# A change to a kernel

A Trainium2 kernel in raw Bass. Each change is traced through the code before it is run; then its result is given, and at the end why.

## The inputs

From the reference program:

~~~python
D_MODEL = 2048
BATCH = 1
SEQ = 1024
DEPTH = 1
D_MIX = D_MODEL
D_CONV = D_MIX // 2
CONV_GROUPS = 8
CONV_WIDTH = 31
D_SSD = D_MIX - D_CONV
SSD_HEAD_DIM = 64
SSD_HEADS = D_SSD // SSD_HEAD_DIM
SSD_GROUPS = 2
SSD_STATE = 128
SSD_CONV_WIDTH = 4
SSD_CHUNK = 128
SSD_XBC = D_SSD + 2 * SSD_GROUPS * SSD_STATE
D_IN_TOTAL = 2 * D_CONV + D_SSD + SSD_XBC + SSD_HEADS
N_EXPERTS = 32
N_EXPERT_GROUPS = 8
EXPERTS_PER_GROUP = N_EXPERTS // N_EXPERT_GROUPS
TOP_K = 2
D_EXPERT = 512
MOE_BLOCK = 128
EPS = 1e-6
kernel_name = "hymba_conformer_ssd_grouped_moe_adaln"
_drawn_inputs = setup_inputs
def setup_inputs(seed: int = 0) -> dict:
    key = jax.random.key(seed)
    ks = jax.random.split(key, 26)
    f32 = jnp.float32
    n = lambda k, s, sc: jax.random.normal(k, s, f32) * sc
    gn = SSD_GROUPS * SSD_STATE
    dt0 = jnp.exp(jax.random.uniform(ks[13], (DEPTH, SSD_HEADS), f32)
                  * (np.log(0.1) - np.log(1e-3)) + np.log(1e-3))
    return {
        "x": n(ks[0], (BATCH, SEQ, D_MODEL), 1.0),
        "c": n(ks[1], (BATCH, D_MODEL), 1.0),
        "w_mod": n(ks[2], (DEPTH, D_MODEL, 6 * D_MODEL), 0.5 * D_MODEL ** -0.5),
        "b_mod": n(ks[3], (DEPTH, 6 * D_MODEL), 0.02),
        "norm1_w": 1.0 + n(ks[4], (DEPTH, D_MODEL), 0.02),
        "w_in": n(ks[5], (DEPTH, D_MODEL, D_IN_TOTAL), D_MODEL ** -0.5),
        "conv_dw_w": n(ks[6], (DEPTH, CONV_WIDTH, D_CONV), CONV_WIDTH ** -0.5),
        "conv_dw_b": n(ks[7], (DEPTH, D_CONV), 0.02),
        "conv_ln_w": 1.0 + n(ks[8], (DEPTH, D_CONV), 0.02),
        "conv_ln_b": n(ks[9], (DEPTH, D_CONV), 0.02),
        "ssd_conv_w": n(ks[10], (DEPTH, SSD_CONV_WIDTH, SSD_XBC), SSD_CONV_WIDTH ** -0.5),
        "ssd_conv_b": n(ks[11], (DEPTH, SSD_XBC), 0.02),
        "a_log": jnp.log(jax.random.uniform(ks[12], (DEPTH, SSD_HEADS), f32, 1.0, 16.0)),
        "dt_bias": dt0 + jnp.log(-jnp.expm1(-dt0)),
        "d_skip": 1.0 + n(ks[14], (DEPTH, SSD_HEADS), 0.02),
        "ssd_norm_w": 1.0 + n(ks[15], (DEPTH, D_SSD), 0.02),
        "w_out": n(ks[16], (DEPTH, D_MIX, D_MODEL), D_MIX ** -0.5),
        "norm2_w": 1.0 + n(ks[17], (DEPTH, D_MODEL), 0.02),
        "w_router": n(ks[18], (D_MODEL, N_EXPERTS), D_MODEL ** -0.5),
        "router_bias": n(ks[19], (N_EXPERTS,), 0.01),
        "w_gate": n(ks[20], (DEPTH, N_EXPERTS, D_MODEL, D_EXPERT), D_MODEL ** -0.5),
        "w_up": n(ks[21], (DEPTH, N_EXPERTS, D_MODEL, D_EXPERT), D_MODEL ** -0.5),
        "w_down": n(ks[22], (DEPTH, N_EXPERTS, D_EXPERT, D_MODEL), D_EXPERT ** -0.5),
        "final_norm_w": 1.0 + n(ks[23], (D_MODEL,), 0.02),
    }
def setup_inputs(seed=0):
    import zlib
    import numpy as np
    out = dict(_drawn_inputs(seed))
    spreads = {}
    factors = {'norm1_w': 3.723,
     'conv_dw_b': 13.842,
     'conv_ln_w': 21.635,
     'conv_ln_b': 23.286,
     'ssd_conv_b': 10.229,
     'd_skip': 51.264,
     'ssd_norm_w': 18.681,
     'final_norm_w': 8.13,
     'norm2_w': 4.422}
    for name, (base, spread) in spreads.items():
        noise = np.random.default_rng([zlib.crc32(name.encode()), seed]).standard_normal(out[name].shape)
        drawn = base * np.exp(spread * noise) if base else spread * noise
        out[name] = __import__('jax').numpy.asarray(drawn.astype(out[name].dtype))
    for name, factor in factors.items():
        out[name] = (out[name] * factor).astype(out[name].dtype)
    return out
~~~

## The kernel

This version passes the check below. Parts that the changes do not touch are left out, as marked.

~~~python
from contextlib import ExitStack
import numpy as np
import concourse.bass as bass
from concourse import mybir
F32 = mybir.dt.float32
U32 = mybir.dt.uint32
I32 = mybir.dt.int32
F32R = mybir.dt.float32r
ALU = mybir.AluOpType
ACT = mybir.ActivationFunctionType
X = mybir.AxisListType.X
ds = bass.ds
P = 128
# ... lines 14 to 16 left out
TT = SEQ // P
DC = 1024
DS = 1024
CT = DC // P
# ... lines 21 to 40 left out
    def __init__(self, eng, sem, base=0):
        self.eng, self.sem, self.base, self.n = eng, sem, base, 0
# ... lines 43 to 46 left out
def hybrid_layer(nc, x, c, w_mod, b_mod, norm1_w, w_in, conv_dw_w, conv_dw_b, conv_ln_w, conv_ln_b,
# ... lines 48 to 54 left out
    ycv_d = scratch("ycv_d", (CT, P, SEQ))
    zs_d = scratch("zs_d", (CT, P, SEQ))
# ... lines 57 to 68 left out
    def sem(name):
        assert name not in sems
        sems[name] = nc.alloc_semaphore(name=name)
        return sems[name]
# ... lines 73 to 82 left out
    with top:
        ps = top.enter_context(nc.psum_tensor("ps", [P, 8 * 512], F32))
# ... lines 85 to 105 left out
        NA, NB = CT, XT // 3
        EARLY, LATE, CHUNKS = 5, 6, 7
        MOD_COLS = (2 * D, 4 * D, 3 * D, 5 * D)
        with ExitStack() as st:
# ... lines 110 to 116 left out
            wm2 = sb(st, "wm2", [P, 2, 1024])
# ... lines 118 to 193 left out
            def mod_slot(r):
                if r < EARLY * NA:
                    return r % 2, r // 2
                m = (r - EARLY * NA) % 3
                return m, (r - EARLY * NA) // 3 + (EARLY * NA // 2 if m < 2 else 0)
# ... lines 199 to 201 left out
            def late_rows(n):
                a = EARLY * NA + LATE * n + max(0, min(n, 9) - 3)
# ... lines 204 to 231 left out
                    eng.wait_ge(s_xtr, 4 * j + q + 1)
                    at = xt_bank(4 * j + q)
                    copy(hT[:, 4 * q:4 * q + 4, j * P:(j + 1) * P],
                         ps[:, at:at + 512].rearrange("p (a b) -> p a b", b=P)).then_inc(done, 1)
            ys_at = [h_at + 1152]
            def over(name, shape, dt=F32, size=4):
                t = nc.alloc_sbuf_tensor_at(name, shape, dt, offset=ys_at[0])
                ys_at[0] += (int(np.prod(shape[1:])) * size + 31) // 32 * 32
                return t
            ys_off = ys_at[0]
            wro_at = (u_at + 31) // 32 * 32
            wraw_o = nc.alloc_sbuf_tensor_at("wraw_o", [P, 3, 512], F32, offset=wro_at)
            wo_v = w_out.rearrange("(t p) n -> p t n", p=P)
            s_wo = [nc.alloc_semaphore(name=f"w_out_loaded{q}") for q in range(3)]
# ... lines 246 to 252 stand in the diff
            xdd = over("xdd", [P, H, HD])
            btok = over("btok", [P, 2, 2, P])
            hst = over("hst", [P, H, HD])
            snrow = over("snrow", [P, DS])
            diagd = over("diagd", [P, CT, P])
            ysj = over("ysj", [P, 512], mybir.dt.bfloat16, 2)
            yssq = over("yssq", [P, TT, 2])
            ystd = over("ystd", [P, TT, 2])
            yrs = over("yrs", [P, TT, 2])
            yt = over("yt", [P, 2, DS])
            yn = over("yn", [P, 2, DS])
            assert ys_at[0] <= dd_at
            css, ecs, elast, decs = dx[6], dx[7], dx[0], dx[1]
            BANK_Y, BANK_O, BANK_X, BANK_C, BANK_T = 0, 1024, 2048, 3072, 3584
# ... lines 267 to 272 stand in the diff
                                                   sem("y_off_done"), sem("states_done"), sem("y_transposed"))
            s_yd, s_bt, s_rel, s_ee, s_ysq, s_sd2, s_hi = (sem("y_diag_done"), sem("b_token_ready"), sem("decay_clipped"),
                                                           sem("decay_ready"), sem("y_squared"), sem("y_std"), sem("y_rounded"))
            s_a, s_b, s_hst, s_ysm, s_xd, s_xdd, s_yz, s_cbm, s_m, s_rs, s_yn, s_lo = (
                sem("y_off_scaled"), sem("state_decayed"), sem("state_updated"), sem("y_summed"), sem("xd_ready"),
                sem("xdd_ready"), sem("y_gated"), sem("cb_masked"), sem("m_ready"), sem("y_rstd"), sem("y_normed"), sem("y_split"))
            def heads(a):
                return a.rearrange("p (h d) -> p h d", d=HD)
            def per_head(a, j):
                return a[:, j, :, None].broadcast_to((P, H, HD))
            def toks(part, g, j):
                return ys[:, j // (TT // 2), 4 * g:4 * g + 4, part, j % (TT // 2), :]
            def tiles(a):
                return a.rearrange("p (q l) -> p q l", l=P)
            def xbc_tile(n):
                return (n + XT // 2) % XT
            def ssd_sync(sp):
# ... lines 290 to 307 left out
                sp.dma_start(xc[:, 0, 0:LAST, :], xbc_d[0:LAST, :, 0:P].rearrange("a p n -> p a n")).then_inc(s_x5, 16)
                sp.wait_ge(s_zs, 16 * NA)
                sp.wait_ge(s_cst, 16)
                load_decay(0)
                load_z(0)
                load_decay(1)
                load_z(1)
                sp.wait_ge(s_xs, 16 * XT)
                load_x(1)
                sp.wait_ge(s_ms, 16 * CHUNKS)
                sp.dma_start(snrow[:], bcast(ssd_norm_w, DS)).then_inc(s_sn, 16)
                for j in range(2, TT):
                    load_decay(j)
                    load_x(j)
                    load_z(j)
# ... lines 323 to 328 stand in the diff
                for g in range(2):
                    pe.matmul(ps[:, BANK_C + g * P:BANK_C + (g + 1) * P], xc[:, j % 3, 8 + g, :], xc[:, j % 3, 10 + g, :],
                              start=True, stop=True)
                for g in range(2):
                    last = pe.transpose(ps[:, BANK_C + (2 + g) * P:BANK_C + (3 + g) * P], xc[:, j % 3, 8 + g, :], ident[:])
                last.then_inc(s_cbp, 1)
            def pe_x(pe, j):
                if j == 0:
                    pe.wait_ge(s_x5, 16)
                    pe.wait_ge(s_x6, 1)
                else:
                    pe.wait_ge(s_yz, j)
                for q in range(CT):
                    last = pe.transpose(ps[:, BANK_X + q * P:BANK_X + (q + 1) * P], xc[:, j % 3, q, :], ident[:])
                last.then_inc(s_xt, 1)
            def pe_z(pe, j):
                pe.wait_ge(s_xd, j + 1)
                pe.wait_ge(s_zl[j % 2], 16 * (j // 2) + 16)
                for q in range(CT):
                    last = pe.transpose(ps[:, BANK_X + q * P:BANK_X + (q + 1) * P], zc[:, j % 2, q, :], ident[:])
                last.then_inc(s_zt, 1)
            def pe_diag(pe, j):
                if j == 0:
                    pe.wait_ge(s_dg, CT)
                pe.wait_ge(s_xd, j + 1)
                pe.wait_ge(s_ysm, j)
# ... lines 355 to 363 left out
            def pe_off(pe, j):
                pe.wait_ge(s_hst, j)
                if j > 1:
                    pe.wait_ge(s_a, j - 1)
# ... lines 368 to 371 left out
            def pe_states(pe, j):
                pe.wait_ge(s_xdd, j + 1)
                pe.wait_ge(s_bt, j + 1)
                if j > 0:
                    pe.wait_ge(s_a, j)
                for g in range(2):
                    last = pe.matmul(ps[:, BANK_O + 512 * g:BANK_O + 512 * g + 512], btok[:, j % 2, g, :],
                                     xdd[:, 8 * g:8 * g + 8, :].rearrange("p h d -> p (h d)"), start=True, stop=True)
                last.then_inc(s_st, 1)
            def pe_y(pe, j, g):
                m = 2 * j + g
                pe.wait_ge(s_yn, m + 1)
                pe.wait_ge(s_lo, m)
                for a in range(4):
# ... lines 386 to 391 stand in the diff
                pe_cb(pe, 0)
                for j in range(TT):
                    pe_x(pe, j)
                    if j > 0:
                        pe_off(pe, j)
                    if j > 1:
                        pe_y(pe, j - 2, 1)
                    if 0 < j < TT - 1:
                        pe_cb(pe, j + 1)
                    pe_z(pe, j)
                    pe_diag(pe, j)
                    if j == 0:
                        pe_cb(pe, 1)
                    if j + 1 < TT:
# ... lines 406 to 414 stand in the diff
                    if j >= 2:
                        act.wait_ge(s_st, j - 1)
                    act.activation(btok[:, j % 2, :, :].rearrange("p g n -> p (g n)"),
                                   ps[:, BANK_C + 2 * P:BANK_C + 4 * P], ACT.Copy).then_inc(s_bt, 1)
                def decay(j, g):
                    if g == 0:
                        act.wait_ge(s_csb[j % 3], 16 * (j // 3) + 16)
                        if j >= 3:
                            act.wait_ge(s_yd, j - 2)
                    for h in range(8 * g, 8 * g + 8):
                        ins = act.activation(ee[:, j % 3, h, :], csb[:, j % 3, h, :], ACT.Relu, scale=-1.0, bias=css[:, j, h:h + 1])
                    ins.then_inc(s_rel, 1)
                    act.wait_ge(s_rel, 2 * j + g + 1)
                    e = ee[:, j % 3, 8 * g:8 * g + 8, :].rearrange("p h l -> p (h l)")
# ... lines 429 to 437 left out
                def round_y(j, g):
                    act.wait_ge(s_ytr, 2 * j + g + 1)
                    act.activation(toks(0, g, j), tiles(ps[:, BANK_T:BANK_T + 512]), ACT.Copy).then_inc(s_hi, 1)
                act.wait_ge(s_wu[2], 2 * (NA + NB))
                copy_b(0)
                for j in range(2):
                    for g in range(2):
                        decay(j, g)
                for j in range(TT):
                    if j > 1:
                        round_y(j - 2, 0)
                    if j > 0:
                        squares(j - 1)
                    if j > 1:
                        round_y(j - 2, 1)
                    if j + 1 < TT:
                        copy_b(j + 1)
                    if j + 2 < TT:
                        for g in range(2):
# ... lines 457 to 462 stand in the diff
                for g in range(2):
                    round_y(TT - 1, g)
            def ssd_vector(dve):
                def mask(j):
                    dve.wait_ge(s_cbp, j + 1)
                    dve.wait_ge(s_bt, j + 1)
                    dve.wait_ge(s_m, 2 * j)
                    dve.tensor_tensor(cbm[:], ps[:, BANK_C:BANK_C + 2 * P].rearrange("p (g l) -> p g l", g=2),
                                      tri[:, None, :].broadcast_to((P, 2, P)), ALU.mult).then_inc(s_cbm, 1)
                    dve.wait_ge(s_cbm, j + 1)
                    for g in range(2):
                        dve.wait_ge(s_ee, 2 * j + g + 1)
                        e = ee[:, j % 3, 8 * g:8 * g + 8, :]
                        dve.tensor_tensor(e, e, cbm[:, g:g + 1, :].broadcast_to((P, 8, P)), ALU.mult).then_inc(s_m, 1)
# ... lines 477 to 482 left out
                def lower(j, g):
                    dve.wait_ge(s_hi, 2 * j + g + 1)
                    dve.tensor_tensor(toks(1, g, j), tiles(ps[:, BANK_T:BANK_T + 512]), toks(0, g, j).bitcast(F32),
                                      ALU.subtract).then_inc(s_lo, 1)
                dve.wait_ge(s_wu[2], 2 * (NA + NB))
                for q in range(CT):
# ... lines 489 to 503 left out
                def gate_y(j):
                    y = yt[:, j % 2, :]
                    dve.wait_ge(s_yd, j + 1)
                    if j == 0:
                        dve.tensor_copy(y, ps[:, BANK_Y:BANK_Y + DS]).then_inc(s_ysm, 1)
                    else:
                        dve.wait_ge(s_a, j)
                        dve.tensor_tensor(y, y, ps[:, BANK_Y:BANK_Y + DS], ALU.add).then_inc(s_ysm, 1)
                    dve.wait_ge(s_ysm, j + 1)
                    dve.wait_ge(s_zt, j + 1)
                    dve.tensor_tensor(y, y, ps[:, BANK_X:BANK_X + DS], ALU.mult).then_inc(s_yz, 1)
                x_dt(0)
                mask(0)
                gate_y(0)
                mask(1)
                dve.wait_ge(s_st, 1)
                dve.tensor_copy(hst[:], heads(ps[:, BANK_O:BANK_O + DS])).then_inc(s_hst, 1)
                for j in range(1, TT):
                    if j > 1:
                        lower(j - 2, 0)
                    x_dt(j)
                    dve.wait_ge(s_yo, j)
                    dve.tensor_tensor(heads(yt[:, j % 2, :]), heads(ps[:, BANK_O:BANK_O + DS]), per_head(ecs, j),
                                      ALU.mult).then_inc(s_a, 1)
                    if j + 1 < TT:
                        mask(j + 1)
# ... lines 530 to 535 stand in the diff
                        dve.wait_ge(s_b, j)
                        dve.tensor_tensor(hst[:], hst[:], heads(ps[:, BANK_O:BANK_O + DS]), ALU.add).then_inc(s_hst, 1)
                lower(TT - 2, 0)
                lower(TT - 2, 1)
                norm(TT - 1)
                for g in range(2):
                    lower(TT - 1, g)
            with nc.Block() as block:
                @block.sync
                def _(sp):
                    for j in range(TT):
                        sp.dma_start(xin[:, j, :], x[j * P:(j + 1) * P, :]).then_inc(s_x[j], 16)
                    def first(k):
                        q, r = k // 3, k % 3
                        if q > 0:
# ... lines 551 to 586 left out
                def _(pool):
# ... lines 588 to 608 left out
                    for r in range(CHUNKS * KT):
# ... lines 610 to 612 left out
                        if r == EARLY * NA + 2:
# ... lines 614 to 635 left out
                def round_w(act, k, it):
                    s = k % 3
                    act.wait_ge(s_w[s], 32 * it + 16 * (k // 3) + 16)
                    act.wait_ge(s_wu[s], 2 * it + k // 3)
                    act.activation(wih[:, s, :, :], wraw_i[:, s, :, :], ACT.Copy).then_inc(s_wr, 1)
                def split_w(dve, k, it):
                    s = k % 3
                    dve.wait_ge(s_wr, 6 * it + k + 1)
                    dve.tensor_tensor(wil[:, s, :, :], wraw_i[:, s, :, :], wih[:, s, :, :].bitcast(F32),
                                      ALU.subtract).then_inc(s_wsp[s], 1)
# ... lines 646 to 673 left out
                def stat2(pe, hi, lo, done):
                    for h in range(2):
                        for src in (hi, lo):
                            last = pe.matmul(ps[:, 3072 + 512 * h:3584 + 512 * h], meanr[:], src[:, 512 * h:512 * h + 512],
                                             start=(src is hi), stop=(src is lo))
# ... lines 679 to 800 left out
                def act_square(act, n, split=True):
# ... lines 802 to 804 left out
                    if split:
                        act.wait_ge(s_sq, n)
                        act.activation(stat_hi[:], sq[:], ACT.Copy).then_inc(s_shi, 1)
                def act_round_conv(act, n):
                    act.wait_ge(s_conv, n)
                    act.wait_ge(s_var, n - 1)
                    act.activation(stat_hi[:], acc[:], ACT.Copy).then_inc(s_ahi, 1)
# ... lines 812 to 830 left out
                def act_pad(act, r, it):
                    tile_done(act, r, it + NA)
                    act.wait_ge(s_cb, 3 * it + r)
                    act.activation(xpad[:, STAPS - 1:], ps[:, 1024 * r:1024 * r + 1024], ACT.Copy).then_inc(s_pad, 1)
# ... lines 835 to 842 left out
                def _(act):
# ... lines 844 to 865 left out
                    for j in range(TT):
                        if j not in EVAC_BY_VECTOR:
                            evacuate_x(act, lambda dst, src: act.activation(dst, src, ACT.Copy), j, s_xea)
                    for k in range(3):
                        round_w(act, k, 0)
                    def round_h(t):
                        act.wait_ge(s_mt, t + 1)
                        act.activation(hh[:, t, :], htmp[t % 3][:], ACT.Copy).then_inc(s_mh, 1)
                    for t in range(KT):
                        if t == 8:
                            round_w(act, 3, 0)
                            round_w(act, 4, 0)
                        round_h(t)
                        if t == 11:
                            round_w(act, 5, 0)
                    def conv_step(it, first=False, last=False):
                        n = it
                        round_w(act, 0, it + 1)
                        if not first:
                            act_square(act, n)
                        round_w(act, 1, it + 1)
                        if not first:
                            act_sd(act, n)
                        round_w(act, 2, it + 1)
# ... lines 890 to 892 left out
                        round_w(act, 3, it + 1)
# ... lines 894 to 897 left out
                        round_w(act, 4, it + 1)
                        round_w(act, 5, it + 1)
# ... lines 900 to 902 left out
                    act.activation(meanr[:], ones[:], ACT.Copy, scale=1.0 / P).then_inc(s_mr, 1)
# ... lines 904 to 909 left out
                    round_w(act, 0, NA + 1)
                    act_square(act, NA, split=False)
                    round_w(act, 1, NA + 1)
# ... lines 913 to 915 left out
                    round_w(act, 2, NA + 1)
# ... lines 917 to 920 left out
                    act.activation(wdh, wdt, ACT.Copy).then_inc(s_wdr, 1)
                    act.activation(acol[:], acol[:], ACT.Exp).then_inc(s_de, 1)
                    act_xbc(act, 1, 0)
                    round_w(act, 3, NA + 1)
                    act_pad(act, 2, 0)
                    act_xbc(act, 2, 0)
                    for i in range(1, NB):
                        more = i + 1 < NB
                        if i > 1:
                            round_w(act, 3, NA + i)
                        act_pad(act, 0, i)
                        if i == 2:
                            act.wait_ge(s_dtp, 1)
                            act.activation(sq[0:2 * H, :], ps[0:2 * H, 3072:4096], ACT.Copy).then_inc(s_dtc, 1)
                        round_w(act, 4, NA + i)
                        act_xbc(act, 0, i)
                        round_w(act, 5, NA + i)
                        act_pad(act, 1, i)
                        if more:
                            round_w(act, 0, NA + i + 1)
# ... lines 941 to 944 left out
                        if more:
                            round_w(act, 1, NA + i + 1)
# ... lines 947 to 957 left out
                        if more:
                            round_w(act, 2, NA + i + 1)
# ... lines 960 to 964 left out
                def dve_centre(dve, n):
                    dve.wait_ge(s_mean, n)
                    dve.wait_ge(s_y, n - 1)
                    dve.tensor_tensor(dd[:], acc[:], ps[:, 3072:4096], ALU.subtract).then_inc(s_d, 1)
                    dve.wait_ge(s_d, n)
                def dve_low(dve, src, lo, n, rounded, done):
                    dve.wait_ge(rounded, n)
                    dve.tensor_tensor(lo[:], src[:], stat_hi[:].bitcast(F32), ALU.subtract).then_inc(done, 1)
# ... lines 973 to 981 left out
                def dve_taps(dve, order, it, k0, k1):
                    for k in range(k0, k1):
                        if k == 0:
# ... lines 985 to 987 left out
                            continue
# ... lines 989 to 1007 left out
                def dve_conv(dve, order, it, first=False):
                    dve_gate(dve, order, it)
                    split_w(dve, 0, it + 1)
# ... lines 1011 to 1013 left out
                    dve_mod(dve, EARLY * it)
# ... lines 1015 to 1017 left out
                    split_w(dve, 1, it + 1)
                    dve_taps(dve, order, it, 7, 9)
                    dve_mod(dve, EARLY * it + 1)
                    dve_taps(dve, order, it, 9, 14)
                    dve_mod(dve, EARLY * it + 2)
# ... lines 1023 to 1025 left out
                    split_w(dve, 2, it + 1)
                    dve_taps(dve, order, it, 15, 19)
                    dve_mod(dve, EARLY * it + 3)
                    dve_taps(dve, order, it, 19, 23)
                    split_w(dve, 3, it + 1)
                    dve_mod(dve, EARLY * it + 4)
                    dve_taps(dve, order, it, 23, TAPS)
                    split_w(dve, 4, it + 1)
# ... lines 1034 to 1036 left out
                    split_w(dve, 5, it + 1)
# ... lines 1038 to 1063 left out
                def _(dve):
# ... lines 1065 to 1068 left out
                    def mods(part):
# ... lines 1070 to 1072 left out
                        for v, dst in enumerate((sh1, sc1)):
                            dve.tensor_tensor(dst[:, cols], both[:, v, :], colv[:, v, cols], ALU.add).then_inc(s_mods, 1)
# ... lines 1075 to 1087 left out
                    def split_h(t):
                        dve.wait_ge(s_mh, t + 1)
                        dve.tensor_tensor(hl[:, t, :], htmp[t % 3][:], hh[:, t, :].bitcast(F32), ALU.subtract).then_inc(s_hl, 1)
# ... lines 1091 to 1107 left out
                    for r in range(2):
                        dve.tensor_copy(vecs[HD * r:HD * r + HD, 0:CT, V_D],
# ... lines 1110 to 1114 left out
                    split_w(dve, 0, 0)
                    split_w(dve, 1, 0)
                    mod_rows(0)
                    split_w(dve, 2, 0)
                    for part in range(NPART):
# ... lines 1120 to 1125 left out
                        if part == 1:
                            split_w(dve, 3, 0)
                        if part == 2:
                            split_w(dve, 5, 0)
                        if part < NPART - 1:
                            mod_rows(part + 1)
                        if part == 1:
                            split_w(dve, 4, 0)
# ... lines 1134 to 1143 left out
                    split_w(dve, 0, NA + 1)
# ... lines 1145 to 1149 left out
                    split_w(dve, 1, NA + 1)
# ... lines 1151 to 1173 left out
                    def cs_copies():
# ... lines 1175 to 1180 left out
                        dve.tensor_tensor(dx[1], dx[0], dx[6], ALU.subtract).then_inc(s_dcs, 1)
# ... lines 1182 to 1184 left out
                    split_w(dve, 2, NA + 1)
# ... lines 1186 to 1188 left out
                    split_w(dve, 3, NA + 1)
                    dve.wait_ge(s_wdr, 1)
                    dve.tensor_tensor(wdl, wdt, wdh.bitcast(F32), ALU.subtract).then_inc(s_wds, 1)
                    dve_xbc(dve, orderb, 2, 0)
                    for i in range(1, NB):
                        more = i + 1 < NB
                        if i > 1:
                            split_w(dve, 3, NA + i)
                        orderb(dve.tensor_copy(vcur3[:], vecs[:, xbc_tile(3 * i):xbc_tile(3 * i) + 3, :]))
                        split_w(dve, 4, NA + i)
                        dve_xbc(dve, orderb, 0, i)
                        split_w(dve, 5, NA + i)
                        if more:
                            split_w(dve, 0, NA + i + 1)
# ... lines 1203 to 1207 left out
                        if more:
                            split_w(dve, 1, NA + i + 1)
                            split_w(dve, 2, NA + i + 1)
# ... lines 1211 to 1223 left out
        sb(ph23, "ys_room", [P, 2, CT, SEQ])
        with ExitStack() as st:
            yc_at = nc.sbuf_base
            yc = sb(st, "yc", [P, 2, CT, 2, TT // 2, P], F32R)
            xa = sb(st, "xa", [P, TT // 2, D])
            g1row = sb(st, "g1row", [P, D])
            woh = sb(st, "woh", [P, 3, 512], F32R)
            wol = sb(st, "wol", [P, 3, 512], F32R)
# ... lines 1232 to 1279 left out
            s_yl = [sem(f"y_conv_loaded{t}") for t in range(CT)]
            s_yhi, s_ylo = sem("y_conv_rounded"), sem("y_conv_split")
            s_wor, s_wos, s_wou = sem("w_out_rounded"), sem("w_out_split"), sem("w_out_used")
# ... lines 1283 to 1295 left out
            KORD = list(range(CT, 2 * CT)) + list(range(CT))
# ... lines 1297 to 1470 left out
            with nc.Block() as block:
# ... lines 1472 to 1511 left out
                def block_end(eng, b, j):
                    if j < HT - 1:
                        eng.wait_ge(s_oa, (HT - 1) * b + j + 1)
                    else:
                        eng.wait_ge(s_wou, KT * (b + 1))
# ... lines 1517 to 1542 left out
                                                 hidT[:, t, h, :], ring[:, slot(o, 8 + d), c0:c0 + 512],
                                                 start=(d == 0), stop=(d == FT - 1))
                        last.then_inc(s_dt[d], 1)
                def transpose_rows(pe, ts):
                    v = xs[:].rearrange("p (c t) -> p t c", t=KT // 2)
                    for t in ts:
                        last = pe.transpose(ps[:, BANK_X + t * P:BANK_X + (t + 1) * P], v[:, t, :], ident[:])
                        if t % 4 == 3:
                            last.then_inc(s_xt2, 1)
                def transpose_hidden(pe, j):
                    pe.wait_ge(s_hb, j + 1)
                    v = hb[:].rearrange("p (c t) -> p t c", t=2)
                    for t in range(2):
                        pe.transpose(ps[:, BANK_H + 512 * t:BANK_H + 512 * t + P], v[:, t, :], ident[:]).then_inc(s_hbt, 1)
                @block.sync
# ... lines 1558 to 1564 stand in the diff
                            sp.dma_start(g1row[:], bcast(b_mod[:, 2 * D:3 * D], D)).then_inc(s_g1b, 16)
                        if g == HALF - 6:
                            sp.wait_ge(s_rst, 64)
                            for v, src in enumerate((modr_d[0, :], modr_d[1, :], b_mod[0, 4 * D:5 * D], b_mod[0, 3 * D:4 * D],
                                                     norm2_w[0])):
                                sp.dma_start(mcol[v * KT:(v + 1) * KT, :], src.rearrange("(t p) -> t p", p=P)).then_inc(s_mcl, 16)
                            sp.dma_start(wr[:], w_router.rearrange("(t p) e -> p t e", p=P)).then_inc(s_wr, 16)
                            for v, src in enumerate((modr_d[0, :], modr_d[1, :], b_mod[0, 4 * D:5 * D], b_mod[0, 3 * D:4 * D],
                                                     norm2_w[0])):
                                sp.dma_start(mod_in[:, v, :].rearrange("c (h t) -> c h t", h=2),
                                             src.rearrange("(h c t) -> c h t", h=2, t=KT // 2)).then_inc(s_mi, 16)
                        if g == HALF + 50:
                            sp.wait_ge(s_tab, 1)
                            sp.dma_start(order_d[:, :], order_w[0:1, :]).then_inc(s_its, 16)
                        if g == HALF + 52:
                            sp.wait_ge(s_its, 16)
                            first_expert = visit(sp, 0)
                        for m in range(5):
                            if g == HALF + 54 + 2 * m:
                                sp.wait_ge(s_wou, HALF + 50 + 2 * m)
                                load(sp, 0, m, first_expert)
                        if g == HALF + 2:
                            sp.wait_ge(s_wou, HALF)
# ... lines 1588 to 1590 left out
                    for m in range(5, 8):
                        sp.wait_ge(s_wou, HALF + 50 + 2 * m)
# ... lines 1593 to 1641 left out
                def _(pool):
# ... lines 1643 to 1647 left out
                    pool.wait_ge(s_wou, 3)
# ... lines 1649 to 1656 left out
                    for j in range(HT, TT):
                        pool.wait_ge(s_wou, HALF + 1 + 4 * (j - HT))
# ... lines 1659 to 1661 left out
                    pool.wait_ge(s_wou, HALF + 4)
# ... lines 1663 to 1665 left out
                    for j in range(HT):
                        pool.wait_ge(s_wou, HALF + 16 + 4 * j)
# ... lines 1668 to 1670 left out
                    for c, (c0, c1) in enumerate(((0, 1024), (1024, 1536))):
                        for j in range(HT, TT):
                            pool.wait_ge(s_res, 16 + 4 + 4 * c + j - HT + 1)
                            pool.wait_ge(s_wou, HALF + 35 + 15 * c + j - HT)
                            pool.dma_start(h2_d[j * P:(j + 1) * P, c0:c1], x1_tile(j)[:, c0:c1]).then_inc(s_h2s[j], 16)
                        for j in range(HT, TT):
                            pool.wait_ge(s_wou, HALF + 39 + 15 * c + j - HT)
# ... lines 1678 to 1721 left out
                    pool.wait_ge(s_pix, 1)
                    pool.wait_ge(s_guq[0], n + 2)
                    pool.wait_ge(s_os, 16 * n)
                    pool.tensor_tensor(pace2[:], ones[:, 0:1], ones[:, 0:1], ALU.mult)
                    pool.indirect_dma_start(out=prow, out_offset=None, in_=x1_d[:, :],
                                            in_offset=bass.IndirectOffsetOnAxis(ap=pix[:], axis=0),
                                            bounds_check=x_tokens, oob_is_err=False).then_inc(s_pr, 16)
                    for b in range(2):
                        pool.wait_ge(s_out[b], 16 * (TT // 2))
                    pool.wait_ge(s_pn, 2)
                    pool.indirect_dma_start(out=out[:, :], out_offset=bass.IndirectOffsetOnAxis(ap=pix[:], axis=0),
                                            in_=prow, in_offset=None,
                                            bounds_check=x_tokens, oob_is_err=False).then_inc(s_ps, 16)
                    pool.wait_ge(s_ps, 16)
# ... lines 1736 to 1741 stand in the diff
                        if k < CT and g < KT:
                            pe.wait_ge(s_ylo, k + 1)
                        for j in range(HT):
                            if i == 0 and g > 0:
                                pe.wait_ge(s_of, HT * (g // KT - 1) + j + 1)
                            hi, lo = y[:, half, k % CT, 0, j, :], y[:, half, k % CT, 1, j, :]
                            dst = ps[:, 512 * j:512 * j + 512]
                            pe.matmul(dst, hi, woh[:, s, :], start=(i == 0), stop=False)
                            pe.matmul(dst, hi, wol[:, s, :], start=False, stop=False)
# ... lines 1751 to 1757 stand in the diff
                            if c in (2, 3):
                                pe.wait_ge(s_rowd, c - 1)
                            if c > 3:
                                pe.wait_ge(s_rc, c - 3)
                            for q in range(2):
                                at = 2048 + 1024 * (c % 2) + 512 * q
                                last = pe.matmul(ps[:, at:at + 512], ones[:], mslot[:, 512 * q:512 * q + 512], start=True, stop=True)
                            last.then_inc(s_row, 1)
                        if g == HALF + 1:
                            pe.wait_ge(s_mcl, 80)
                            pe.wait_ge(s_rc, 4)
                            pe.transpose(ps[:, 3072:3072 + 5 * KT], mcol[0:5 * KT, :], ident[0:5 * KT, 0:5 * KT]).then_inc(s_mct, 1)
                        if g == HALF + 7:
                            pe.wait_ge(s_wrs, 2)
# ... lines 1772 to 1838 left out
                            pe.wait_ge(s_xs, j + 2)
                            transpose_rows(pe, range(7))
                            transpose_hidden(pe, j)
                            transpose_rows(pe, range(7, 8))
                            down(pe, j, o)
                        begin = end
                    pe.wait_ge(s_pix, 4)
                    for k, rows in enumerate((orow, orow2)):
                        pe.wait_ge(s_or, n_items + k)
                        for a in range(2):
                            for c in range(2):
                                at = PATCH + HALF_ROW * a + 512 * c
                                last = pe.matmul(ps[:, at:at + 512], psel[BLK * a:BLK * a + BLK, k, :],
                                                 rows[BLK * a:BLK * a + BLK, 512 * c:512 * c + 512], start=(k == 0), stop=(k == 1))
                            if k == 1:
# ... lines 1854 to 1859 stand in the diff
                        act.wait_ge(s_yl[t], 16)
                        for h in range(2):
                            ins = act.activation(yc[:, h, t, 0, :, :],
                                                 landing(t)[:, 512 * h:512 * h + 512].rearrange("p (j m) -> p j m", m=P), ACT.Copy)
                        ins.then_inc(s_yhi, 1)
                    def squares(b, js=range(HT)):
                        for j in js:
                            jj = HT * (b // 4) + j
                            act.wait_ge(s_res, HT * b + j + 1)
                            if b + j > 0:
                                act.wait_ge(s_sqp, HT * b + j)
                            act.activation(sqj[:], x1_tile(jj)[:, 512 * (b % 4):512 * (b % 4) + 512], ACT.Square,
                                           accum_out=ssqp[:, jj, b % 4:b % 4 + 1]).then_inc(s_sqp, 1)
                    def std(half):
                        act.wait_ge(s_sq2, half + 1)
                        act.activation(std2[:, HT * half:HT * half + HT], ssq2[:, HT * half:HT * half + HT], ACT.Sqrt,
                                       bias=epsc[:], scale=1.0 / D).then_inc(s_std2, 1)
                    def evacuate(j, q):
                        g = group(j, q)
                        act.wait_ge(s_xt, g + 1)
                        if j < HT and q == 0:
                            if j > 0:
                                act.wait_ge(s_ll, j)
                        if j >= HT and q == 0:
                            act.wait_ge(s_ll, HT)
                            act.wait_ge(s_h2s[j - HT], 16)
                            act.wait_ge(s_x1[j - HT], 16)
                        act.activation(x1T_tile(j)[:, 512 * q:512 * q + 512], ps[:, tbank(g):tbank(g) + 512],
                                       ACT.Copy).then_inc(s_xe, 1)
                    def exp_logits(half):
# ... lines 1890 to 1899 stand in the diff
                            act.dma_start(biasr[:], row_of(router_bias).broadcast_to((P, E))).then_inc(s_bi, 16)
                        if 1 <= g <= CT:
                            round_y(g - 1)
                        for c in range(6):
                            if g == LOADS[c]:
                                if c > 0:
                                    act.wait_ge(s_row, c)
                                if c > 2:
                                    act.wait_ge(s_rst, 16 * (c - 2))
                                act.dma_start(mslot[:], modp_d[c, :, :]).then_inc(s_mp, 16)
                            if c >= 2 and g == SUMS[c] + 4:
                                act.wait_ge(s_row, c + 1)
                                at = 2048 + 1024 * (c % 2)
                                act.activation(mslot[0:1, :], ps[0:1, at:at + 1024], ACT.Copy).then_inc(s_rc, 1)
                                act.wait_ge(s_rc, c - 1)
# ... lines 1915 to 1928 left out
                        for j in range(HT):
                            if g == xt_piece(j) + 7:
# ... lines 1931 to 1933 left out
                                act.activation(lgt[:], ps[:, BANK_L:BANK_L + P], ACT.Copy).then_inc(s_lc, 1)
                        if g == HALF + 63:
                            act.wait_ge(s_ll, HT + 1)
                            act.activation(lgl[:].rearrange("p j m -> p (j m)"), ps[:, BANK_L:BANK_L + HT * P], ACT.Copy).then_inc(s_lc, 1)
# ... lines 1938 to 1955 left out
                    act.activation(g2row[:], ps[:, BANK_G2:BANK_G2 + HALF_ROW], ACT.Copy).then_inc(s_g2, 1)
# ... lines 1957 to 2005 left out
                def _(dve):
# ... lines 2007 to 2157 left out
                        tt(pairs[:], key[:, None, :].broadcast_to((P, E, E)), key[:, :, None].broadcast_to((P, E, E)), ALU.is_gt)
                    def place_experts():
                        red(rank[:], pairs[:], ALU.add)
                        order(dve.tensor_copy(rank_i[:], rank[:]))
                        ts(bits_i[:, 0, :], rank_i[:], E // 4 - 1, None, ALU.bitwise_and)
                        ts(bits_i[:, 1, :], rank_i[:], E // 4, None, ALU.bitwise_and)
                        order(dve.tensor_copy(bits[:], bits_i[:]))
                        ts(step_i[:], bits[:, 0, :], 3.0, 3.0, ALU.mult, ALU.add)
                        ts(step_i[:], step_i[:], E // 4 - 1, None, ALU.bitwise_and)
                        order(dve.tensor_copy(key[:], step_i[:]))
                        ts(pos[:], rank[:], float(E // 2) - 0.5, None, ALU.is_gt)
                        order(dve.scalar_tensor_tensor(out=pos[:], in0=key[:], scalar=4.0, in1=pos[:], op0=ALU.mult, op1=ALU.subtract))
                        ts(bits[:, 1, :], bits[:, 1, :], -2.0 / (E // 4), 3.0, ALU.mult, ALU.add)
                        tt(pos[:], pos[:], bits[:, 1, :], ALU.add)
                    def store_order():
# ... lines 2173 to 2183 stand in the diff
                            for h in range(2):
                                ins = dve.tensor_tensor(yc[:, h, t, 1, :, :],
                                                        landing(t)[:, 512 * h:512 * h + 512].rearrange("p (j m) -> p j m", m=P),
                                                        yc[:, h, t, 0, :, :].bitcast(F32), ALU.subtract)
                            ins.then_inc(s_ylo, 1)
                        for c in range(2):
                            if g == (10, 15)[c]:
                                dve.wait_ge(s_row, c + 1)
                                dve.wait_ge(s_g1b, 16)
                                dve.tensor_tensor(g1row[:, halves[c]], ps[:, 2048 + 1024 * c:3072 + 1024 * c], g1row[:, halves[c]],
                                                  ALU.add).then_inc(s_rowd, 1)
                        if g == KT:
                            dve.wait_ge(s_rowd, 2)
                        if b >= 0 and g % KT in (0, 1):
# ... lines 2198 to 2436 left out
~~~

## The check

Each version is built for the chip and then run in the instruction-level simulator with its race detector on. The run must end, and the outputs must be finite and agree with the reference within bounds. A version can fail by a data race, a semaphore race, a deadlock, NaN or inf, wrong values, a read of memory that it has not written, or a refusal by the build. The simulator fills memory that was never written with NaN and refuses most reads of bytes that still belong to an earlier tile.

## Change 1, to the kernel above

~~~diff
--- before.py
+++ after.py
@@ -246,7 +246,11 @@
             ys = over("ys", [P, 2, CT, 2, TT // 2, P], F32R)
             xc = over("xc", [P, 3, XT, P])
             zc = over("zc", [P, 2, CT, P])
+            csb_at = ys_at[0]
             csb = over("csb", [P, 3, H, P])
+            EARLY = 3
+            woh0 = nc.alloc_sbuf_tensor_at("first_woh", [P, EARLY, 512], F32R, offset=csb_at)
+            wol0 = nc.alloc_sbuf_tensor_at("first_wol", [P, EARLY, 512], F32R, offset=csb_at + EARLY * 512 * 4)
             ee = over("ee", [P, 3, H, P])
             cbm = over("cbm", [P, 2, P])
             xd = over("xd", [P, H, HD])
@@ -267,6 +271,7 @@
             s_ch = [sem(f"chunk_loaded{b}") for b in range(3)]
             s_zl = [sem(f"z_chunk_loaded{b}") for b in range(2)]
             s_csb = [sem(f"cs_rows_loaded{b}") for b in range(3)]
+            s_w0r, s_w0s = sem("first_w_out_rounded"), sem("first_w_out_split")
             s_x5, s_x6 = sem("first_x_tiles_loaded"), sem("last_x_tile_written")
             s_sn, s_dg, s_h0 = sem("norm_w_loaded"), sem("d_diagonals_ready"), sem("state_zeroed")
             s_cbp, s_xt, s_zt, s_yo, s_st, s_ytr = (sem("cb_done"), sem("x_transposed2"), sem("z_transposed"),
@@ -323,6 +328,9 @@
                 sp.wait_ge(s_cb, XT)
                 for q in range(3):
                     sp.dma_start(wraw_o[:, q, :], wo_v[:, CT + q, 0:512]).then_inc(s_wo[q], 16)
+                for q in range(EARLY):
+                    sp.wait_ge(s_w0s, q + 1)
+                    sp.dma_start(wraw_o[:, q, :], wo_v[:, CT + EARLY + q, 0:512]).then_inc(s_wo[q], 16)
             def pe_cb(pe, j):
                 pe.wait_ge(s_ch[j % 3], 16 * (j // 3) + 16)
                 pe.wait_ge(s_cbm, j)
@@ -386,6 +394,14 @@
                     last = pe.transpose(ps[:, BANK_T + a * P:BANK_T + (a + 1) * P],
                                         yn[:, j % 2, 512 * g + a * P:512 * g + (a + 1) * P], ident[:])
                 last.then_inc(s_ytr, 1)
+            def first_piece(pe, g, js):
+                pe.wait_ge(s_w0s, g + 1)
+                for j in js:
+                    hi, lo = ys[:, 0, g, 0, j, :], ys[:, 0, g, 1, j, :]
+                    dst = ps[:, 512 * j:512 * j + 512]
+                    pe.matmul(dst, hi, woh0[:, g, :], start=(g == 0), stop=False)
+                    pe.matmul(dst, hi, wol0[:, g, :], start=False, stop=False)
+                    pe.matmul(dst, lo, woh0[:, g, :], start=False, stop=False)
             def ssd_tensor(pe):
                 pe.wait_ge(s_pad, XT)
                 pe.wait_ge(s_csr, 3)
@@ -406,9 +422,17 @@
                         pe_states(pe, j)
                     if j > 0:
                         pe_y(pe, j - 1, 0)
+                pe.wait_ge(s_a, TT - 1)
+                for g in range(2):
+                    first_piece(pe, g, (2, 3))
                 pe_y(pe, TT - 2, 1)
-                for g in range(2):
-                    pe_y(pe, TT - 1, g)
+                first_piece(pe, 2, (2, 3))
+                pe.wait_ge(s_ysm, TT)
+                first_piece(pe, 0, (0, 1))
+                pe_y(pe, TT - 1, 0)
+                first_piece(pe, 1, (0, 1))
+                pe_y(pe, TT - 1, 1)
+                first_piece(pe, 2, (0, 1))
             def ssd_scalar(act):
                 def copy_b(j):
                     act.wait_ge(s_cbp, j + 1)
@@ -457,6 +481,9 @@
                             decay(j + 2, g)
                     if j == 0:
                         act.wait_ge(s_ys, 16 * NA)
+                for q in range(EARLY):
+                    act.wait_ge(s_wo[q], 16)
+                    act.activation(woh0[:, q, :], wraw_o[:, q, :], ACT.Copy).then_inc(s_w0r, 1)
                 round_y(TT - 2, 0)
                 squares(TT - 1)
                 round_y(TT - 2, 1)
@@ -530,6 +557,11 @@
                     if j > 1:
                         lower(j - 2, 1)
                     norm(j - 1)
+                    if j == TT - 1:
+                        for q in range(EARLY):
+                            dve.wait_ge(s_w0r, q + 1)
+                            dve.tensor_tensor(wol0[:, q, :], wraw_o[:, q, :], woh0[:, q, :].bitcast(F32),
+                                              ALU.subtract).then_inc(s_w0s, 1)
                     gate_y(j)
                     if j + 1 < TT:
                         dve.wait_ge(s_st, j + 1)
@@ -1558,7 +1590,7 @@
                 def _(sp):
                     for g in range(PIECES):
                         n, k = (g // KT) % 4, KORD[g % KT]
-                        if g >= 3:
+                        if g >= 2 * EARLY:
                             sp.wait_ge(s_wos, g - 2)
                             sp.dma_start(wraw_o[:, g % 3, :], wo_v[:, k, n * 512:(n + 1) * 512]).then_inc(s_wo[g % 3], 16)
                         if g == 6:
@@ -1736,6 +1768,8 @@
                 @block.tensor
                 def _(pe):
                     for g in range(PIECES):
+                        if g < EARLY:
+                            continue
                         half, i, k, s = g // HALF, g % KT, KORD[g % KT], g % 3
                         pe.wait_ge(s_wos, g + 1)
                         y = ys if k >= CT else yc
@@ -1751,7 +1785,7 @@
                             last = pe.matmul(dst, lo, woh[:, s, :], start=False, stop=(i == KT - 1))
                             if i == KT - 1 and j < HT - 1:
                                 last.then_inc(s_oa, 1)
-                        last.then_inc(s_wou, 1)
+                        last.then_inc(s_wou, EARLY + 1 if g == EARLY else 1)
                         if g in SUMS:
                             c = SUMS.index(g)
                             pe.wait_ge(s_mp, 16 * c + 16)
@@ -1854,6 +1888,13 @@
                                 last.then_inc(s_pmm, 1)
                 @block.scalar
                 def _(act):
+                    def round_w(g):
+                        act.wait_ge(s_wo[g % 3], 16 * (g // 3) + 16)
+                        if g >= 2 * EARLY:
+                            act.wait_ge(s_wou, g - 2)
+                        act.activation(woh[:, g % 3, :], wraw_o[:, g % 3, :], ACT.Copy).then_inc(s_wor, EARLY + 1 if g == EARLY else 1)
+                    for g in range(EARLY, 2 * EARLY):
+                        round_w(g)
                     for t in range(2):
                         act.dma_start(landing(t), ycv_d[t, :, :]).then_inc(s_yl[t], 16)
                     def round_y(t):
@@ -1890,10 +1931,8 @@
                         act.wait_ge(s_ls, half + 1)
                         act.activation(rex[:, HT * half:HT * half + HT, :], lsum, ACT.Exp, scale=-1.0).then_inc(s_rex, 1)
                     for g in range(PIECES):
-                        act.wait_ge(s_wo[g % 3], 16 * (g // 3) + 16)
-                        if g >= 3:
-                            act.wait_ge(s_wou, g - 2)
-                        act.activation(woh[:, g % 3, :], wraw_o[:, g % 3, :], ACT.Copy).then_inc(s_wor, 1)
+                        if g >= 2 * EARLY:
+                            round_w(g)
                         if g + 2 < CT:
                             act.dma_start(landing(g + 2), ycv_d[g + 2, :, :]).then_inc(s_yl[g + 2], 16)
                         if g == CT:
@@ -2173,11 +2212,16 @@
                         red(key[:], pairs[:], ALU.add)
                         dve.tensor_copy(order_w[:], key[:]).then_inc(s_tab, 1)
                     halves = (slice(0, 1024), slice(1024, 2048))
+                    def split_w(g):
+                        dve.wait_ge(s_wor, g + 1)
+                        dve.tensor_tensor(wol[:, g % 3, :], wraw_o[:, g % 3, :], woh[:, g % 3, :].bitcast(F32),
+                                          ALU.subtract).then_inc(s_wos, EARLY + 1 if g == EARLY else 1)
+                    for g in range(EARLY, 2 * EARLY):
+                        split_w(g)
                     for g in range(PIECES):
                         b = g // KT - 1
-                        dve.wait_ge(s_wor, g + 1)
-                        dve.tensor_tensor(wol[:, g % 3, :], wraw_o[:, g % 3, :], woh[:, g % 3, :].bitcast(F32),
-                                          ALU.subtract).then_inc(s_wos, 1)
+                        if g >= 2 * EARLY:
+                            split_w(g)
                         if 1 <= g <= CT:
                             t = g - 1
                             dve.wait_ge(s_yhi, t + 1)
~~~

### Trace

1. Hunks in order.
 - Hunk 1: names `csb_at`, binds `EARLY = 3`, aliases `woh0` and `wol0` onto the `csb` bytes.
 - Hunk 2: semaphores `s_w0r`, `s_w0s`.
 - Hunk 3: a second round of three `w_out` loads into `wraw_o`, on `s_wo[q]`.
 - Hunks 4 and 5: `first_piece` on TensorE; writes PSUM columns 512*j, j = 0..3, reads `ys`; interleaved with the last `pe_y` calls.
 - Hunks 6 and 7: ScalarE rounds into `woh0`; VectorE writes `wol0` at j = 7.
 - Hunks 8 to 10: loads start at g = 6, TensorE skips g < 3, `s_wou` gets +4 at g = 3.
 - Hunks 11 to 13: `round_w(g)` and `split_w(g)` for g = 3..5 hoisted, `s_wor` and `s_wos` get +4 at g = 3.

2. Bytes of the alias. `csb` is 3*16*128*4 = 24,576 bytes per partition. `woh0` takes 3*512*4 = 6,144 and `wol0` starts at +6,144, ending at 12,288. Slot 0 (8,192 bytes) and half of slot 1 are covered, and the total does not grow. The last readers are `decay(6)` in slot 0 and `decay(7)` in slot 1, issued by ScalarE under `if j + 2 < TT` at j = 4 and 5. The next line, `act.wait_ge(s_rel, 2 * j + g + 1)`, makes ScalarE wait for those reads to complete before it later writes `woh0`. VectorE writes `wol0` after `s_w0r`. The loads filling `csb` were waited on through `s_csb`. The alias closes.

3. `wraw_o`. The first loads bring `s_wo[q]` to 16, which ScalarE waits for. VectorE subtracts after `dve.wait_ge(s_w0r, q + 1)` and raises `s_w0s`; the reload waits `s_w0s >= q + 1`, so both readers are done. The reload brings `s_wo[q]` to 32. In the next block `round_w(3)` waits 16*1+16 = 32. This closes.

4. PSUM of `first_piece`. j = 2, 3 are columns 1024..2047, which is `BANK_O`; j = 0, 1 are `BANK_Y`. `pe.wait_ge(s_a, TT - 1)` is 7, met after VectorE read the offset product of chunk 7. The last state add, raising `s_hst`, comes before that in VectorE's order and is waited by `pe_off`. `pe.wait_ge(s_ysm, TT)` is 8, met after `gate_y(7)` read `BANK_Y`. The interleaved transposes use `BANK_T` = 3584, another bank. The accumulation group opens only at g == 0 in each bank, and later pieces use start=False, so the bits are cleared once.

5. `ys` reads. j = 0..3 of half 0 were written by `round_y` and `lower` of chunks 0..3. `pe_y(6, 0)` waits `s_lo >= 12`, which covers chunks 0..5, and its `lower` waited on `s_hi`. Could the wait on `s_w0s` be circular? VectorE splits after `norm(6)`, whose squares ScalarE issues in its j = 7 trip; the copies into `woh0` need only `s_wo`. No TensorE work after `pe_y(6, 0)` is required. Closed.

6. Counts of the output block. `s_wor`, `s_wos` and `s_wou` each jump to 4 at g = 3, then rise by one, so after piece g they equal g + 1 as before. `round_w(6)` waits `s_wou >= 4`, piece 3; the load for g = 6 waits `s_wos >= 4`. Rounds and splits of 3..5 use three separate slots of `woh` and `wol`. KORD[3..5] are CT+3..CT+5, and the reload fetched `CT + EARLY + q`, the same rows. These agree with a value of 3.

7. The name `EARLY`. The function already has `EARLY, LATE, CHUNKS = 5, 6, 7` inside `with top:`. The new `EARLY = 3` stands inside `with ExitStack() as st:` in the same function, `hybrid_layer`. No new function scope lies between: `mod_slot`, `late_rows`, `over` are nested functions that end before it. So is it a new variable? It is not; it rebinds the one of value 5. Python closures look the name up when called, and the engine bodies in `with nc.Block() as block:` come after the rebinding. Thus `mod_slot`, `late_rows`, `if r == EARLY * NA + 2` and `dve_mod(dve, EARLY * it + ...)` all run with 3.

8. The VectorE trips under 3. `dve_conv` makes five calls per iteration with rows `EARLY * it` to `EARLY * it + 4`.
 - With 5: it = 0 takes 0..4, it = 1 takes 5..9, it = 7 takes 35..39. Each row once.
 - With 3: it = 0 takes 0..4, it = 1 takes 3..7, it = 4 takes 12..16, it = 7 takes 21..25. Rows 3, 4, 6, 7 and so on are taken twice.
 - `late_rows` starts at 3*8 = 24 instead of 40, so 24 and 25 come again.
 The other end: the original start for n = 11 is 40+66+6 = 112 = CHUNKS*KT. Now it is 24+66+6 = 96. A further step of LATE would reach 102, so by the printed start formula rows near 111 are not reached.

9. What the repeat does to the buffer. `wm2` has two row slots, and `mod_slot(r)` gives r % 2 with use r // 2 for r < 24. The row loads and the body of `dve_mod` are left out. The slot-and-use pair is the shape of a ring handshake: use k of a slot waits for k earlier uses. Under that shape, it = 0 gives slot 1 two uses (rows 1, 3). In it = 1 row 3 is taken again, a third use. Row 7, use 3 of slot 1, is thereby let in while row 5 in the same slot is still to be read. VectorE's wait for row 5 is already met by row 5's own load, so its read and row 7's DMA write have nothing between them. Row 3's second visit likewise meets a slot that row 5 is being loaded into. A single count instead of one per slot runs ahead the same way.

10. Later consequences. Even if the timing were harmless, repeated rows would be accumulated twice or replaced by other rows' weights, so the modulation would be wrong. The loading loop's range is still 112 rows. `sp.wait_ge(s_ms, 16 * CHUNKS)` may hang if the last chunk never finishes, but the lines that raise `s_ms` are left out, and that wait is in the later part of the block.

11. Weighing. The new alias, PSUM reuse and jumped counts all close. The rebinding of `EARLY` is certain and breaks the pairing of row loads and row reads during the first conv iterations. The first thing met should be a load into a `wm2` slot unordered with VectorE's read of it, ahead of the wrong sums and of a possible hang at the chunk count. The exact handshake being unprinted, a hang is the main alternative. The forecast is a data race.

Verdict before the run: it fails with a data race (chance of passing: 4 in 100).

### Result

The version failed with a data race.

~~~text
RaceCondition: Single-core race (core 0)
READ(wm2) without proper synchronization with prior op WRITE(wm2) that updates wmod2_loaded1 to 48, but this READ only waited on wmod2_loaded1 >= 32. The prior op is SDMA packets on SWDGE queue 0 (qPoolDynamic) engines 0,1,2,3,4,5,6,7,8,9,10,11,12,13,14,15 (#5 on engine 0).
Prior Instruction I-406 :  PL DMACopy wait:S[wmod2_summed1]>=2 out=[dt.float32@wm2_set+1024:[[2048, 128], [1, 1024]]] in=[dt.float32@in_w_mod_dram_set+65536:[[196608, 128], [1, 1024]]] queue=qPoolDynamic mode=Copy oob_is_err=True cce_op=AluOpType.bypass single_packet=False ant_dge_precooked=False  update:S[wmod2_loaded1]+=16
Current Instruction I-4689 : DVE TensorScalarPtr wait:S[wmod2_loaded1]>=32 out=[dt.float32@macc2_set:[[1024, 128], [1, 1024]]] in=[dt.float32@wm2_set+1024:[[2048, 128], [1, 1024]], dt.float32@cact_set+3:[[16, 128], [1, 1]], dt.float32@macc2_set:[[1024, 128], [1, 1024]]] op0=AluOpType.mult reverse0=False op1=AluOpType.add reverse1=False apply_transpose=False is_tensor_scalar_addr=False is_scalar_tensor_tensor=True is_tensor_tensor_scan=False negate_second_output=False  update:S[wmod2_summed1]++1
~~~

## Trying a fix

Steps 7 to 9 found this; it is step 9's second visit of row 3. I-4689 reads `cact` column 3 behind `wmod2_loaded1` >= 32, while I-406, row 5's load, raises it to 48. The new constant needs its own name everywhere; the old 5 must stay.

~~~diff
--- before.py
+++ after.py
@@ -249,7 +249,7 @@
             csb_at = ys_at[0]
             csb = over("csb", [P, 3, H, P])
-            EARLY = 3
-            woh0 = nc.alloc_sbuf_tensor_at("first_woh", [P, EARLY, 512], F32R, offset=csb_at)
-            wol0 = nc.alloc_sbuf_tensor_at("first_wol", [P, EARLY, 512], F32R, offset=csb_at + EARLY * 512 * 4)
+            WO_EARLY = 3
+            woh0 = nc.alloc_sbuf_tensor_at("first_woh", [P, WO_EARLY, 512], F32R, offset=csb_at)
+            wol0 = nc.alloc_sbuf_tensor_at("first_wol", [P, WO_EARLY, 512], F32R, offset=csb_at + WO_EARLY * 512 * 4)
             ee = over("ee", [P, 3, H, P])
             cbm = over("cbm", [P, 2, P])
@@ -329,7 +329,7 @@
                 for q in range(3):
                     sp.dma_start(wraw_o[:, q, :], wo_v[:, CT + q, 0:512]).then_inc(s_wo[q], 16)
-                for q in range(EARLY):
+                for q in range(WO_EARLY):
                     sp.wait_ge(s_w0s, q + 1)
-                    sp.dma_start(wraw_o[:, q, :], wo_v[:, CT + EARLY + q, 0:512]).then_inc(s_wo[q], 16)
+                    sp.dma_start(wraw_o[:, q, :], wo_v[:, CT + WO_EARLY + q, 0:512]).then_inc(s_wo[q], 16)
             def pe_cb(pe, j):
                 pe.wait_ge(s_ch[j % 3], 16 * (j // 3) + 16)
@@ -482,5 +482,5 @@
                     if j == 0:
                         act.wait_ge(s_ys, 16 * NA)
-                for q in range(EARLY):
+                for q in range(WO_EARLY):
                     act.wait_ge(s_wo[q], 16)
                     act.activation(woh0[:, q, :], wraw_o[:, q, :], ACT.Copy).then_inc(s_w0r, 1)
@@ -559,5 +559,5 @@
                     norm(j - 1)
                     if j == TT - 1:
-                        for q in range(EARLY):
+                        for q in range(WO_EARLY):
                             dve.wait_ge(s_w0r, q + 1)
                             dve.tensor_tensor(wol0[:, q, :], wraw_o[:, q, :], woh0[:, q, :].bitcast(F32),
@@ -1591,5 +1591,5 @@
                     for g in range(PIECES):
                         n, k = (g // KT) % 4, KORD[g % KT]
-                        if g >= 2 * EARLY:
+                        if g >= 2 * WO_EARLY:
                             sp.wait_ge(s_wos, g - 2)
                             sp.dma_start(wraw_o[:, g % 3, :], wo_v[:, k, n * 512:(n + 1) * 512]).then_inc(s_wo[g % 3], 16)
@@ -1769,5 +1769,5 @@
                 def _(pe):
                     for g in range(PIECES):
-                        if g < EARLY:
+                        if g < WO_EARLY:
                             continue
                         half, i, k, s = g // HALF, g % KT, KORD[g % KT], g % 3
@@ -1786,5 +1786,5 @@
                             if i == KT - 1 and j < HT - 1:
                                 last.then_inc(s_oa, 1)
-                        last.then_inc(s_wou, EARLY + 1 if g == EARLY else 1)
+                        last.then_inc(s_wou, WO_EARLY + 1 if g == WO_EARLY else 1)
                         if g in SUMS:
                             c = SUMS.index(g)
@@ -1891,8 +1891,8 @@
                     def round_w(g):
                         act.wait_ge(s_wo[g % 3], 16 * (g // 3) + 16)
-                        if g >= 2 * EARLY:
+                        if g >= 2 * WO_EARLY:
                             act.wait_ge(s_wou, g - 2)
-                        act.activation(woh[:, g % 3, :], wraw_o[:, g % 3, :], ACT.Copy).then_inc(s_wor, EARLY + 1 if g == EARLY else 1)
-                    for g in range(EARLY, 2 * EARLY):
+                        act.activation(woh[:, g % 3, :], wraw_o[:, g % 3, :], ACT.Copy).then_inc(s_wor, WO_EARLY + 1 if g == WO_EARLY else 1)
+                    for g in range(WO_EARLY, 2 * WO_EARLY):
                         round_w(g)
                     for t in range(2):
@@ -1932,5 +1932,5 @@
                         act.activation(rex[:, HT * half:HT * half + HT, :], lsum, ACT.Exp, scale=-1.0).then_inc(s_rex, 1)
                     for g in range(PIECES):
-                        if g >= 2 * EARLY:
+                        if g >= 2 * WO_EARLY:
                             round_w(g)
                         if g + 2 < CT:
@@ -2216,10 +2216,10 @@
                         dve.wait_ge(s_wor, g + 1)
                         dve.tensor_tensor(wol[:, g % 3, :], wraw_o[:, g % 3, :], woh[:, g % 3, :].bitcast(F32),
-                                          ALU.subtract).then_inc(s_wos, EARLY + 1 if g == EARLY else 1)
-                    for g in range(EARLY, 2 * EARLY):
+                                          ALU.subtract).then_inc(s_wos, WO_EARLY + 1 if g == WO_EARLY else 1)
+                    for g in range(WO_EARLY, 2 * WO_EARLY):
                         split_w(g)
                     for g in range(PIECES):
                         b = g // KT - 1
-                        if g >= 2 * EARLY:
+                        if g >= 2 * WO_EARLY:
                             split_w(g)
                         if 1 <= g <= CT:
~~~

With the new constant under its own name, `EARLY` stays 5, so each modulation row is visited once and `late_rows` starts at 40 again. No size or count of the change moves. The risk lies in what the first fault hid: the alias on `csb`, the PSUM groups carried across the block, and the skipped pieces if `SUMS`, which is not printed, held one below 3. The waits traced for these hold, so a pass is likely. Chance of passing: 84 in 100.

The patched version passed the check.

The run confirms that the fault is gone and that nothing it had hidden fails in the check; the patched version was not run on a chip. The patch cures the fault by names alone. It adds no wait and gives up no part of the change. Every printed use of the new 3 is renamed, and the code shows no other place to mend. The alias and the jumped counts passed together, not each alone. That `SUMS` holds nothing below 3 was a guess at a left-out line.

## Why change 1 failed

Python decides the case: a closure looks a name up when it is called, so a rebinding in `hybrid_layer` reaches bodies written above it. The 5 protected these lines before the change, with one visit per row. The message gives the other rule: a read and a write of the same bytes need an order between them, in this slot by a wait of the read on the write's count or of the write on the read's. Here the load of row 5 waits for two reads of the slot, and the repeated read of row 3 is a third. A higher wait on that read would not help, since it would then read row 5 against `cact` column 3. A chip would be harmed: the Trainium skill's page "DMA: Bandwidth & Descriptors" says only the full count means that the data has landed.

The trace in hindsight. Steps 7 and 8 decided it, with the sentence of step 9 on row 3's second visit, which is the reported pair; these hold. Step 9 rested on left-out lines for the handshake; the message shows the loaded and summed counts of slot 1, as that step supposed. Its row 5 against row 7 pair was not reported. The wrong sums of step 10 and its possible hang at `sp.wait_ge(s_ms, 16 * CHUNKS)` were not run to; the patched version has neither source, because `EARLY` is 5 again. It keeps the alias, the PSUM reuse and the jumped counts of steps 2 to 6, and the check accepts them together.

To carry over. When a change adds a constant inside a long Python function, check whether that name is already bound there and read by closures that run later. Recount their loops with the new value.
